# A change to a kernel

A Trainium2 kernel in raw Bass. Each change is traced through the code before it is run; then its result is given, and at the end why.

## The inputs

From the reference program:

~~~python
D_MODEL = 1024
BATCH = 1
SEQ = 256
DEPTH = 2
DEC_BATCH = 1
DEC_SEQ = 512
PAST_LEN = 128
N_MIXERS = 2
D_FF = 2816
FFN_RESIDUAL_WEIGHT = 0.5
CONV_WIDTH = 31
CONV_HALF = CONV_WIDTH // 2
N_HEADS = 8
QK_NOPE_DIM = 128
QK_ROPE_DIM = 64
V_HEAD_DIM = 128
Q_LORA_RANK = 384
KV_LORA_RANK = 256
ROPE_THETA = 10000.0
Q_BLOCK = 128
NORM_EPS = 1e-6
kernel_name = 'hybrid_conformer_mla_encoder'
_drawn_inputs = setup_inputs
def setup_inputs(seed: int = 0) -> dict:
    key = jax.random.key(seed)
    ks = iter(jax.random.split(key, 64))
    def w(shape, fan_in):
        return jax.random.normal(next(ks), shape, jnp.float32) * fan_in ** -0.5
    def g(n):
        return 1.0 + 0.01 * jax.random.normal(next(ks), (n,), jnp.float32)
    def b(n):
        return 0.01 * jax.random.normal(next(ks), (n,), jnp.float32)
    p = {}
    p['x_prompt'] = jax.random.normal(next(ks), (BATCH, SEQ, D_MODEL), jnp.float32)
    p['x_sample'] = jax.random.normal(next(ks), (DEC_BATCH, DEC_SEQ, D_MODEL), jnp.float32)
    def add_ffn(prefix):
        p[prefix + '_pre_g'] = g(D_MODEL)
        p[prefix + '_w_gate'] = w((D_MODEL, D_FF), D_MODEL)
        p[prefix + '_w_up'] = w((D_MODEL, D_FF), D_MODEL)
        p[prefix + '_w_down'] = w((D_FF, D_MODEL), D_FF)
        p[prefix + '_post_g'] = g(D_MODEL)
    add_ffn('l0_ffn1')
    p['l0_mix_pre_g'] = g(D_MODEL)
    p['l0_conv_w_pw1'] = w((D_MODEL, 2 * D_MODEL), D_MODEL)
    p['l0_conv_b_pw1'] = b(2 * D_MODEL)
    p['l0_conv_w_dw'] = w((CONV_WIDTH, D_MODEL), CONV_WIDTH)
    p['l0_conv_b_dw'] = b(D_MODEL)
    p['l0_conv_ln_g'] = g(D_MODEL)
    p['l0_conv_ln_b'] = b(D_MODEL)
    p['l0_conv_w_pw2'] = w((D_MODEL, D_MODEL), D_MODEL)
    p['l0_conv_b_pw2'] = b(D_MODEL)
    p['l0_mix_post_g'] = g(D_MODEL)
    add_ffn('l0_ffn2')
    add_ffn('l1_ffn1')
    p['l1_mix_pre_g'] = g(D_MODEL)
    p['l1_mla_w_dq'] = w((D_MODEL, Q_LORA_RANK), D_MODEL)
    p['l1_mla_q_norm_g'] = g(Q_LORA_RANK)
    p['l1_mla_w_uq'] = w((Q_LORA_RANK, N_HEADS * (QK_NOPE_DIM + QK_ROPE_DIM)), Q_LORA_RANK)
    p['l1_mla_w_dkv'] = w((D_MODEL, KV_LORA_RANK + QK_ROPE_DIM), D_MODEL)
    p['l1_mla_kv_norm_g'] = g(KV_LORA_RANK)
    p['l1_mla_w_uk'] = w((KV_LORA_RANK, N_HEADS * QK_NOPE_DIM), KV_LORA_RANK)
    p['l1_mla_w_uv'] = w((KV_LORA_RANK, N_HEADS * V_HEAD_DIM), KV_LORA_RANK)
    p['l1_mla_w_o'] = w((N_HEADS * V_HEAD_DIM, D_MODEL), N_HEADS * V_HEAD_DIM)
    p['l1_mix_post_g'] = g(D_MODEL)
    add_ffn('l1_ffn2')
    return p
def setup_inputs(seed=0):
    import zlib
    import numpy as np
    out = dict(_drawn_inputs(seed))
    spreads = {}
    factors = {'l0_ffn1_pre_g': 7.749,
     'l0_ffn1_post_g': 8.0,
     'l0_mix_pre_g': 7.321,
     'l0_conv_b_pw1': 4.33,
     'l0_conv_ln_g': 5.233,
     'l0_conv_ln_b': 4.063,
     'l0_mix_post_g': 7.168,
     'l0_ffn2_pre_g': 8.0,
     'l0_ffn2_post_g': 8.0,
     'l1_ffn1_pre_g': 8.0,
     'l1_ffn1_post_g': 8.0,
     'l1_mix_pre_g': 8.0,
     'l1_mla_q_norm_g': 8.0,
     'l1_mla_kv_norm_g': 8.0,
     'l1_mix_post_g': 64.0,
     'l1_ffn2_pre_g': 64.0,
     'l1_ffn2_post_g': 64.0,
     'l0_conv_b_dw': 4.219,
     'l0_conv_b_pw2': 3.575}
    for name, (base, spread) in spreads.items():
        noise = np.random.default_rng([zlib.crc32(name.encode()), seed]).standard_normal(out[name].shape)
        drawn = base * np.exp(spread * noise) if base else spread * noise
        out[name] = __import__('jax').numpy.asarray(drawn.astype(out[name].dtype))
    for name, factor in factors.items():
        out[name] = (out[name] * factor).astype(out[name].dtype)
    return out
~~~

## The kernel

This version passes the check below. Parts that the changes do not touch are left out, as marked.

~~~python
from contextlib import ExitStack
from itertools import count
import concourse.bass as bass
from concourse import mybir
F32 = mybir.dt.float32
F32R = mybir.dt.float32r
I32 = mybir.dt.int32
ALU = mybir.AluOpType
ACT = mybir.ActivationFunctionType
AX_X = mybir.AxisListType.X
P = 128
D_MODEL = 1024
KT = D_MODEL // P
D_FF = 2816
PROMPT, SAMPLE = 256, 512
TOK = PROMPT + SAMPLE
TILES = TOK // P
HALF = TOK // 2
WIDE = 512
EPS = 1e-6
SUBS = ("ffn", "conv", "ffn", "ffn", "mla", "ffn")
# ... lines 22 to 41 left out
PHASES = 4
# ... lines 43 to 46 left out
OUT_N = FAR + SAMPLE // PHASES
IN_N = OUT_N + STEPS - 1
NEAR, PHASE_TOK = PROMPT // PHASES, TOK // PHASES
GROUPS = PHASES * len(SPREAD_CHUNKS)
LATE = 6
HEADS = 8
NOPE, ROPE, VDIM = 128, 64, 128
Q_RANK, KV_RANK = 384, 256
QT, KVT = Q_RANK // P, KV_RANK // P
LAT = QT + KVT + 1
KV_COLS = KV_RANK + ROPE
PAIRS = HEADS // 2
# ... lines 59 to 64 stand in the diff
    return ROOT_GAIN / factor / float(count) ** 0.5
def root_eps(factor=1.0):
    return EPS * (ROOT_GAIN / factor) ** 2
def factor(b):
    return 0.5 if SUBS[b] == "ffn" else 1.0
# ... lines 70 to 72 left out
QN_UNIT, KV_UNIT = (3, 9, 11, 13), (8, 10, 12, 14)
UNIT0, SLOT, LOADED, UNIT, SUM_NO = [], [], [], {}, {}
def place_units():
    for b, kind in enumerate(SUBS):
        UNIT0.append(len(SLOT))
        free, turn = [list(range(4)), list(range(4, 8))], 0
        def group(names, loaded=4, after=(0, 1, 2, 3)):
            slots = free[turn % 2]
# ... lines 81 to 114 left out
def row_unit(b, c, h=0):
    if SUBS[b] == "ffn":
        return UNIT["row", b, c // 2 * 2, h]
    return UNIT0[b] + (2 * KT if SUBS[b] == "conv" else 15) + c
# ... lines 119 to 124 left out
PRE_ROW, POST_ROW, PW2_ROW, Q_ROW, KV_ROW, ROWS = 0, 6, 12, 13, 14, 15
PRODUCTS7 = (("A11", "B11"), ("S2", "T2"), ("A12", "B21"), ("S3", "T3"), ("S1", "T1"), ("A22", "T4"), ("S4", "B22"))
PAIR_UNIT = {"B11": (0, 0), "B21": (0, 1), "T3": (1, 0), "B22": (1, 1), "T1": (2, 0), "T2": (2, 1), "T4": (3, 0)}
PAIR_BANKS = ((0, 1, 2), (3, 6, 7))
# ... lines 129 to 140 left out
Q_KEYS = [(0, PROMPT) if t < 2 else (PROMPT, SAMPLE) for t in range(TILES)]
# ... lines 142 to 147 left out
        self.lat, self.lat_turn = {}, {}
# ... lines 149 to 156 left out
    def add(self, us, *step):
        self.steps.append(step)
        self.clock += us
    def free(self, unit, *event):
        self.freed[unit] = event
        self.free_at[unit] = self.clock
# ... lines 163 to 179 left out
def plan():
    s = Plan()
    def up(b, c, half, middle=()):
# ... lines 183 to 364 left out
    for b, kind in enumerate(SUBS):
# ... lines 366 to 414 left out
        else:
# ... lines 416 to 450 left out
            for t in range(TILES):
# ... lines 452 to 456 left out
                if t == 1:
                    s.weights(until=UNIT0[b] + KV_UNIT[0])
                if t in (2, 4):
                    s.add(1.6, "proj", 0, (t - 2) // 2)
            s.add(0.45, "rope_turn", 5)
            for i in range(2, 6):
                s.add(1.0, "proj", 0, i)
# ... lines 464 to 469 left out
                n, t, h = next(early)
                down(b, n, t, h, next(placed))
            for n in range(QK + 2):
# ... lines 473 to 486 stand in the diff
                    early_down()
                if n >= 2:
                    s.add(0.4, "probs_turn", n - 2)
                if n >= 5 and n % 2 == 1:
                    s.add(0.6, "value", (n - 5) // 2)
                    if n == 5 + 2 * (3 * (HEADS - 1) - 1):
                        for i in range(4, 7):
                            s.free(UNIT0[b] + i, "attention", 3 * (HEADS - 1))
# ... lines 495 to 497 left out
            s.free(UNIT0[b] + 7, "attention", QK // 2)
            for n, t, h in early:
                down(b, n, t, h, next(placed))
            s.weights(until=row_unit(b, 7))
# ... lines 502 to 505 left out
def trunk(nc, x_in, weights, vectors, rows, rope_in, spread_in, bias_in, ident_in, y_out, x_kept):
    work = plan()
    with ExitStack() as ctx:
        place, spot = [(nc.sbuf_base + 31) // 32 * 32], {}
# ... lines 510 to 516 left out
        def over(name, shape, offset, dt=F32):
            return nc.alloc_sbuf_tensor_at(name, shape, dt, offset=offset)
# ... lines 519 to 528 left out
        g_post = sbuf("g_post", [P, D_MODEL])
        act_out = sbuf("act_out", [P, 2, WIDE])
# ... lines 531 to 533 left out
        rope = sbuf("rope", [P, TILES, 2, ROPE])
# ... lines 535 to 538 left out
        spare = (place[0] + 31) // 32 * 32
        room = nc.sbuf_usable_end - spare
# ... lines 541 to 551 left out
        blank = over("blank", [P, 2 * P], spot["hid"])
        cin = over("cin", [P, CIN_SLOTS, D_MODEL], spot["y"])
        co = over("co", [P, KT, TOK], spot["hid"])
        pacc = over("pacc", [P, 2, CONV_OUT], spare)
        spread_w_at = (spare + 2 * CONV_OUT * 4 + 31) // 32 * 32
        spread_w = over("spread_w", [P, 2, SPREAD * GROUP], spread_w_at)
        spread_at = spread_w_at + 2 * SPREAD * GROUP * 4
        late_spread_w = over("late_spread_w", [P, GROUPS - LATE, SPREAD * GROUP], spot["xn"])
        out_bias = over("out_bias", [P, GROUPS], spread_at)
        phased = [over(f"phased{i}", [P, PHASES, IN_N], spot[n]) for i, n in enumerate(("g_pre", "g_post"))]
        tap_out = [t[:, 0:CONV_OUT] for t in (y[:, 4, :], y[:, 5, :], junk)]
        xh = over("xh", [P, 2, D_MODEL], spare)
        zs = over("zs", [P, 2, KT, P], spare + 2 * D_MODEL * 4)
        lat_tok = over("lat_tok", [P, TILES, Q_RANK + KV_RANK], spare)
        lat = over("lat", [P, 2, LAT, TOK], spot["y"], F32R)
        lat_g = over("lat_g", [P, Q_RANK + KV_RANK], spot["hid"] + 4 * TOK * 4)
        qn = over("qn", [P, 2, 2, TOK], spot["hid"] + 4 * TOK * 4, F32R)
# ... lines 569 to 577 stand in the diff
               over("pt0_lo", [P, KEYS, 2 * P], spot["w_stage"] + 7 * D_MODEL * 4, F32R)],
# ... lines 579 to 585 stand in the diff
        pre_loaded, post_loaded, lat_g_loaded = sem("pre_loaded"), sem("post_loaded"), sem("lat_g_loaded")
        w_loaded = [sem(f"w_loaded{s}") for s in range(RING)]
        w_rounded, w_split = sem("w_rounded"), sem("w_split")
        up_full, act_done, prod_done, h_hi, up_done = (
            sem(n) for n in ("up_full", "act_done", "prod_done", "h_hi", "up_done"))
        out_full, y_done, y_sq, y_gain, x_done, x_sq = (
            sem(n) for n in ("out_full", "y_done", "y_sq", "y_gain", "x_done", "x_sq"))
# ... lines 593 to 612 left out
        proj_full, proj_hi, proj_done = sem("proj_full"), sem("proj_hi"), sem("proj_done")
# ... lines 614 to 616 left out
        pv_full, o_hi, o_done, stored = sem("pv_full"), sem("o_hi"), sem("o_done"), sem("stored")
        def cols(half):
            return slice(half * HALF, (half + 1) * HALF)
        def toks(t):
            return slice(t * P, (t + 1) * P)
# ... lines 622 to 654 left out
        def wait_free(engine, u):
# ... lines 656 to 666 left out
            elif what == "proj":
                engine.wait_ge(proj_full, n)
            else:
                engine.wait_ge(pv_full, n)
        def qr(h, i, rows_, cols_):
            return xn[rows_, i, h + 1, cols_] if h + 1 < HEADS else qr7[i][rows_, cols_]
# ... lines 673 to 679 stand in the diff
            def places(i):
                even = [(xn[0:ROPE, i, 1:8:2, toks(t)], (0, 4))]
                odd = [(xn[ROPE:P, i, 2:7:2, toks(t)], (0, 3)), (qr7[i][ROPE:P, toks(t)].rearrange(
                    "p (a n) -> p a n", a=1), (3, 1))]
# ... lines 684 to 707 left out
        def _(sp):
            def row(to, n, loaded):
                sp.dma_start(to, rows[n:n + 1, :].broadcast_to([P, D_MODEL])).then_inc(loaded, 16)
            def load(u):
                sp.dma_start(w_stage[:, SLOT[u], :], weights[WHERE[u]]).then_inc(w_loaded[SLOT[u]], 16)
            def load_x(t):
                sp.dma_start(x[:, t, :], x_in[toks(t), :]).then_inc(x_loaded[t], 16)
# ... lines 715 to 741 left out
            row(g_pre[:, :], PRE_ROW, pre_loaded)
# ... lines 743 to 754 left out
            row(g_post[:, :], POST_ROW, post_loaded)
            sp.dma_start(vec[:, :], vectors).then_inc(vec_loaded, 16)
            sp.dma_start(rope[:, :, :, :], rope_in).then_inc(rope_loaded, 16)
            load(6)
# ... lines 759 to 765 stand in the diff
                        sp.wait_ge(y_gain, TILES * b)
                        row(g_post[:, :], POST_ROW + b, post_loaded)
                    if u == middle and kind != "mla" and b + 1 < len(SUBS):
                        sp.wait_ge(xn_ready, TILES * (b + 1))
                        row(g_pre[:, :], PRE_ROW + b + 1, pre_loaded)
                if u == UNIT0[1] + 12:
                    sp.wait_ge(pair_done, 4 * (CHUNKS - PLAIN) // 2)
                    sp.dma_start(out_bias[:, :], bias_in).then_inc(bias_loaded, 16)
                    load_spread(0)
                    load_spread(1)
                if u == UNIT0[2]:
                    sp.wait_ge(y_done, work.out_start[1] + 2 * TILES)
                    row(g_pre[:, :], PRE_ROW + 2, pre_loaded)
                if u == UNIT0[4] + LATENT_W:
                    sp.wait_ge(out_full, work.out_end[3])
                    sp.dma_start(lat_g[:, 0:Q_RANK], rows[Q_ROW:Q_ROW + 1, 0:Q_RANK].broadcast_to([P, Q_RANK])
                                 ).then_inc(lat_g_loaded, 16)
                    sp.dma_start(lat_g[:, Q_RANK:], rows[KV_ROW:KV_ROW + 1, 0:KV_RANK].broadcast_to([P, KV_RANK])
                                 ).then_inc(lat_g_loaded, 16)
                wait_free(sp, u)
                if u == row_unit(4, 7):
                    row(g_pre[:, :], PRE_ROW + 5, pre_loaded)
                load(u)
                if u == UNIT0[1] + 15:
                    for r in range(PHASES):
                        send(3, r)
                elif u == row_unit(1, 1):
                    load_spread(2)
                    load_spread(3)
                elif u == row_unit(1, 3):
# ... lines 796 to 800 left out
                elif u == row_unit(1, 7):
# ... lines 802 to 810 left out
            for t in range(TILES - 1):
                sp.wait_ge(x_done, norm_no(5, t) + 1)
                sp.dma_start(y_out[toks(t), :], x[:, t, :]).then_inc(stored, 16)
            for h in range(2):
                sp.wait_ge(x_done, norm_no(5, TILES - 1) + 1 + h)
                sp.dma_start(y_out[toks(TILES - 1), half_row(h)], x[:, TILES - 1, half_row(h)]).then_inc(stored, 16)
            sp.wait_ge(stored, 16 * (TILES + 1))
        @block.gpsimd
        def _(pool):
            done = [0, 0]
            for kind, *at in work.steps:
# ... lines 822 to 825 left out
                if kind == "rope_q" and at[0] < 4:
# ... lines 827 to 829 left out
                    for h in (2 * at[0], 2 * at[0] + 1):
                        other = own_rows(h + 1)
                        for i in range(2):
# ... lines 833 to 835 left out
                            pool.memset(qr(h, i, other, slice(0, TOK)).bitcast(F32), 0.0).then_inc(blanks, 1)
                elif kind == "split":
# ... lines 838 to 845 left out
                    pool.tensor_tensor(w_lo[:, s, 0:n], w_stage[:, s, 0:n], w_hi[:, s, 0:n].bitcast(F32),
                                       ALU.subtract).then_inc(w_split, 1)
                elif kind == "sums":
# ... lines 849 to 853 left out
                    pool.tensor_tensor(t12[:, 0:WIDE], b2[:, 0:WIDE], b1[:, 0:WIDE], ALU.subtract).then_inc(w_sum, 1)
                    pool.wait_ge(w_sum, n + 1)
                    pool.tensor_tensor(t12[:, WIDE:], b2[:, WIDE:], t12[:, 0:WIDE], ALU.subtract).then_inc(w_sum, 1)
                    pool.tensor_tensor(b2[:, 0:WIDE], b2[:, WIDE:], b2[:, 0:WIDE], ALU.subtract).then_inc(w_sum, 1)
                    pool.wait_ge(w_sum, n + 2)
                    pool.tensor_tensor(t4[:, 0:WIDE], b1[:, WIDE:], t12[:, WIDE:], ALU.subtract).then_inc(w_sum, 1)
                elif kind == "gain":
# ... lines 861 to 864 left out
                    if t == 0:
                        pool.wait_ge(post_loaded, 16 * (b + 1))
                    pool.tensor_tensor(y[:, t, :], y[:, t, :], g_post[:, :], ALU.mult).then_inc(y_gain, 1)
# ... lines 868 to 883 left out
                elif kind == "back":
                    t, = at
                    for i in range(2):
                        k = slice(4 * i, 4 * i + 4)
                        pool.wait_ge(ln_hi, 2 * t + i + 1)
                        pool.tensor_tensor(xn[:, 1, k, toks(t)], zs[:, t % 2, k, :], xn[:, 0, k, toks(t)].bitcast(F32),
                                           ALU.subtract).then_inc(ln_done, 1)
        @block.tensor
        def _(pe):
            def mm3(out, a, m, start, stop):
                pe.matmul(out, a[0], m[0], start=start, stop=False)
                pe.matmul(out, a[0], m[1], start=False, stop=False)
                return pe.matmul(out, a[1], m[0], start=False, stop=stop)
# ... lines 897 to 900 left out
            def both(t, k, c):
                return [t[:, i, k, c] for i in range(2)]
            def unit(u, c0, n):
                return [t[:, SLOT[u], c0:c0 + n] for t in (w_hi, w_lo)]
            def flat(s0, s1, c0, n):
                return [t[:, s0:s1, :].rearrange("p a n -> p (a n)")[:, c0:c0 + n] for t in (w_hi, w_lo)]
            def up(b, c, half, part, q):
                bank, u, r = 2 * (q % 2), column_unit(b, c), q - work.up_start[b]
# ... lines 909 to 916 left out
                for k in range(4 * part, 4 * part + 4):
                    for g in range(2):
                        mm = mm3(ps[:, bank + g, 0:HALF], unit(u + g, k * P, P), both(xn, k, cols(half)),
                                 k == 0, k == KT - 1)
                if part == 1:
                    mm.then_inc(up_full, 1)
            def winograd(b, c, g, i, m):
# ... lines 924 to 936 left out
                for k in range(4):
                    mm = mm3(ps[:, PAIR_BANKS[g][i % 3], 0:HALF], unit(u + unit_, column * WIDE + k * P, P),
                             [input_block(a, j, k) for j in range(2)], k == 0, k == 3)
                mm.then_inc(pair_full, 1)
            def down(b, n, t, h, j, d):
                c0, nc_ = blocks(b)[n]
                last = n == len(blocks(b)) - 1
                if SUBS[b] == "ffn":
                    if t == 0:
                        pe.wait_ge(w_split, row_unit(b, c0 + nc_ - 1, h) + 1)
# ... lines 947 to 953 stand in the diff
                    pe.wait_ge(ln_done, 2 * t + n + 1)
                else:
                    pe.wait_ge(o_done, 3 * (c0 + nc_ - 1) + t // 2 + 1)
# ... lines 957 to 965 left out
                for k in range(nc_):
                    if SUBS[b] == "mla" and (t, h) == (0, 0):
                        pe.wait_ge(w_split, row_unit(b, c0 + k) + 1)
                    if SUBS[b] == "ffn" and t in (0, 3) and h == 0:
# ... lines 970 to 973 left out
                    if SUBS[b] == "ffn":
                        src, w = both(hid, k, toks(t)), unit(row_unit(b, c0 + k, h), k % 2 * WIDE, WIDE)
                    else:
                        src, w = both(xn, c0 + k, toks(t)), unit(row_unit(b, c0 + k), h * WIDE, WIDE)
                    mm = mm3(ps[:, out_bank(b, last, j), :], src, w, k == 0, k == nc_ - 1)
                mm.then_inc(out_full, 1)
            def turn(b, t):
                no = norm_no(b, t)
                pe.wait_ge(xn_ready, no + 1)
                for i in range(2):
                    if t in (2, 4) and b > 0:
                        pe.wait_ge(y_done, work.out_end[b - 1] - (2 if t == 2 else 0))
                    elif t in (0, 1) and no > 0:
                        pe.wait_ge(turn_done, 2 * (no - 1) + i + 1)
                    elif t in (3, 5):
                        pe.wait_ge(turn_done, 2 * (no - 2) + i + 1)
                    for k in range(4):
                        mm = pe.transpose(ps[:, turn_bank(t) + i, k * P:(k + 1) * P],
                                          y[:, t, (4 * i + k) * P:(4 * i + k + 1) * P], ident[:, :])
                    mm.then_inc(turn_full, 1)
                if b == 0 and t < 3:
                    keep_busy(0, (5, 3, 2)[t], blank)
            def taps(c, r, g):
# ... lines 997 to 1002 left out
                for m in range(STEPS):
                    mm = pe.matmul(ps[:, 6 + r // 2, r % 2 * 2 * P:r % 2 * 2 * P + OUT_N],
                                   spread_of(g)[:, m * P:(m + 1) * P],
                                   phased[g // PHASES % 2][:, r, m:m + OUT_N], start=m == 0, stop=m == STEPS - 1)
                mm.then_inc(taps_full, 1)
            def stats(t):
# ... lines 1009 to 1015 left out
                for k in range(KT):
# ... lines 1017 to 1021 left out
                    if k in CHAINED_CHUNKS:
                        src = co[:, k, toks(t)] if t < 2 else co[:, k, PROMPT + t - 2:TOK:PHASES]
                    elif t < 2:
                        pe.transpose(out, co[:, k, (2 * t + 1) * PHASE_TOK - NEAR:(2 * t + 1) * PHASE_TOK + NEAR], ident[:, :])
                        out, src = out[0:NEAR, :], co[:, k, 2 * t * PHASE_TOK:2 * t * PHASE_TOK + NEAR]
                    else:
                        src = co[:, k, (t - 2) * PHASE_TOK + NEAR:(t - 1) * PHASE_TOK]
                    mm = pe.transpose(out, src, ident[:, :])
                mm.then_inc(ln_full, 1)
            def back(t):
                base = LN_BANKS[t % 3]
                for i in range(2):
                    pe.wait_ge(ln_xh, 2 * t + i + 1)
                    for k in range(4 * i, 4 * i + 4):
                        mm = pe.transpose(ps[:, base + i, k % 4 * P:(k % 4 + 1) * P],
                                          xh[:, t % 2, k * P:(k + 1) * P], ident[:, :])
                    mm.then_inc(ln_back, 1)
                if t == 0:
                    keep_busy(4, 10)
            def latent(which, t, i):
                pe.wait_ge(turn_done, 2 * norm_no(4, t + 1))
                pe.wait_ge(w_split, UNIT0[4] + (3 if which == "q" else 7))
# ... lines 1044 to 1048 left out
                for k in range(KT):
                    w = flat(0, 3, k * n, n) if which == "q" else flat(4, 8, k * n, n)
                    mm = mm3(ps[:, i % 4, 0:n], both(xn, k, toks(t)), w, k == 0, k == KT - 1)
                mm.then_inc(lat_full, 1)
            def lat_turn(which, t):
                pe.wait_ge(lat_done, work.lat[which, t] + 1)
# ... lines 1055 to 1059 left out
                bank, c0 = lat_bank(which, t), 0 if which == "q" else Q_RANK
                for k in range(3):
                    src = key_tok[t] if c0 + k * P == Q_RANK + KV_RANK else lat_tok[:, t, c0 + k * P:c0 + (k + 1) * P]
                    mm = pe.transpose(ps[:, bank, k * P:(k + 1) * P], src, ident[:, :])
                mm.then_inc(lat_turn_full, 1)
            def rope_q(t):
                pe.wait_ge(lat_turned, work.lat_turn["q", t] + 1)
                pe.wait_ge(w_split, UNIT0[4] + 8)
# ... lines 1068 to 1071 left out
                for k in range(QT):
                    mm = mm3(ps[:, t % 2, :], both(lat, k, toks(t)), flat(4, 8, KT * KV_COLS + k * WIDE, WIDE),
                             k == 0, k == QT - 1)
                mm.then_inc(rq_full, 1)
            def rope_turn(t):
                if t >= 2:
                    pe.wait_ge(qr_done, t - 1)
                keep_busy(6 + t % 2, {0: 9, 5: 12}.get(t, 0))
                pe.wait_ge(rq_done, t + 1)
                for p in range(PAIRS):
                    mm = pe.transpose(ps[:, 6 + t % 2, p * P:(p + 1) * P], act_out[:, t % 2, p * P:(p + 1) * P],
# ... lines 1083 to 1089 stand in the diff
                    pe.wait_ge(lat_done, 11 + no)
                    pe.wait_ge(lat_turned, work.lat_turn["q", 3 * no + 2] + 1)
                else:
                    pe.wait_ge(proj_done, no - 1)
                    pe.wait_ge(lat_turned, 2 * TILES)
                if i < 2:
                    u = UNIT0[4] + QN_UNIT[p]
                    pe.wait_ge(w_split, u + 1)
                    for k in range(QT):
                        mm = mm3(ps[:, bank, 0:HALF], unit(u, k * 2 * P + e, P), both(lat, k, cols(i)),
                                 k == 0, k == QT - 1)
                elif i < 4:
                    u = UNIT0[4] + KV_UNIT[p]
                    pe.wait_ge(w_split, u + 1)
                    for k in range(KVT):
                        mm = mm3(ps[:, bank, 0:HALF], unit(u, k * 4 * P + e, P), both(lat, QT + k, cols(i - 2)),
# ... lines 1106 to 1121 stand in the diff
                    pe.wait_ge(qr_done, TILES)
                else:
                    pe.wait_ge(s_exp, n - 1)
                out, ks = ps[:, n % 2, 0:nk], slice(k0, k0 + nk)
                mm3(out, [qn[:, h % 2, i, toks(t)] for i in range(2)],
                    [keys_of(h, i)[:, ks] for i in range(2)], True, False)
                mm3(out, [qr(h, i, slice(0, P), toks(t)) for i in range(2)], [lat[:, i, LAT - 1, ks] for i in range(2)],
                    False, True).then_inc(s_full, 1)
            def probs_turn(n):
# ... lines 1131 to 1134 left out
                for k in range(nk // P):
                    mm = pe.transpose(ps[:, 4 + n % 2, k * P:(k + 1) * P], probs[:, n % 3, k * P:(k + 1) * P],
                                      ident[:, :])
                mm.then_inc(pt_full, 1)
            def value(j):
# ... lines 1140 to 1147 stand in the diff
                    mm = mm3(ps[:, 6 + j % 2, 0:2 * P], [values_of(h, i)[:, k0 // P + k, :] for i in range(2)],
                             [pt[j % 2][i][:, k, :] for i in range(2)], k == 0, k == nk // P - 1)
                mm.then_inc(pv_full, 1)
            pe.wait_ge(blank_ready, 1)
# ... lines 1152 to 1185 left out
        def _(act):
            def split(u):
# ... lines 1188 to 1192 left out
                act.activation(w_hi[:, s, 0:n], w_stage[:, s, 0:n], ACT.Copy).then_inc(w_rounded, 1)
            def up(b, c, half, part, q):
                if part == 0:
                    return
                bank = 2 * (q % 2)
# ... lines 1198 to 1203 left out
                else:
                    act.activation(act_out[:, q % 2, 0:HALF], ps[:, bank, 0:HALF], ACT.Silu).then_inc(act_done, 1)
# ... lines 1206 to 1210 left out
            def winograd(b, c, g, i, m):
                no = m // 2
                if i == 0:
# ... lines 1214 to 1216 left out
                    act.activation(first_p[:, :], ps[:, PAIR_BANKS[g][0], 0:HALF], ACT.Copy).then_inc(pair_first, 1)
                elif i in (2, 4, 5, 6):
# ... lines 1219 to 1223 left out
                    else:
                        act.wait_ge(pair_prod, 4 * no + o + 1)
                        act.activation(hid[:, 0, hid_chunk(c) + chunk, cols(half)], ps[:, PAIR_BANKS[1][i % 3], 0:HALF],
                                       ACT.Copy).then_inc(pair_hi, 1)
            def block_sum(b, n):
                i, part = SUM_STEPS[n]
                if part == "s":
                    act.wait_ge(sum_step, 16 * FFNS.index(b) + n + 1)
                    act.activation(sums[i][:, 0], raw_sums[i][:, 1], ACT.Copy).then_inc(sum_hi, 1)
            def spill(b, t):
                act.wait_ge(xn_ready, norm_no(b, t) + 1)
                act.dma_start(x_kept[toks(t), :], x[:, t, :]).then_inc(spilled, 16)
            def reload(b):
                act.wait_ge(pair_full, 7 * work.pairs[b, CHUNKS - 2, 1] + 4)
                for t in range(TILES):
                    act.dma_start(x[:, t, :], (x_kept if b > 0 else x_in)[toks(t), :]).then_inc(x_loaded[t], 16)
            squares = [(x_loaded[0], 0)]
            def squared(ins, done, n):
                ins.then_inc(done, 1)
# ... lines 1243 to 1264 left out
            def turn(b, t):
                for i in range(2):
                    act.wait_ge(turn_full, 2 * norm_no(b, t) + i + 1)
                    act.activation(xn[:, 0, 4 * i:4 * i + 4, toks(t)], ps[:, turn_bank(t) + i, :].rearrange(
                        "p (a n) -> p a n", a=4), ACT.Copy).then_inc(turn_hi, 1)
# ... lines 1270 to 1286 left out
            def back(t):
                base = LN_BANKS[t % 3]
                for i in range(2):
# ... lines 1290 to 1292 left out
                    for k in range(4 * i, 4 * i + 4):
                        ins = act.activation(zs[:, t % 2, k, :], ps[:, base + i, k % 4 * P:(k % 4 + 1) * P],
                                             ACT.Silu, bias=v("ln_b", k), scale=v("ln_g", k))
                    ins.then_inc(ln_act, 1)
                    act.wait_ge(ln_act, 2 * t + i + 1)
                    act.activation(xn[:, 0, 4 * i:4 * i + 4, toks(t)], zs[:, t % 2, 4 * i:4 * i + 4, :], ACT.Copy
                                   ).then_inc(ln_hi, 1)
            def latent(which, t, i):
                n = Q_RANK if which == "q" else KV_RANK
# ... lines 1302 to 1305 left out
            def lat_turn(which, t):
                k0, bank = 0 if which == "q" else QT, lat_bank(which, t)
                act.wait_ge(lat_turn_full, work.lat_turn[which, t] + 1)
                act.activation(lat[:, 0, k0:k0 + 3, toks(t)], ps[:, bank, 0:3 * P].rearrange(
                    "p (a n) -> p a n", a=3), ACT.Copy).then_inc(lat_hi, 1)
            def rope_turn(t):
                act.wait_ge(rq_turn_full, t + 1)
                for e, (hi, _) in enumerate(rope_places(t)):
                    for to, (p0, n) in hi:
# ... lines 1315 to 1331 stand in the diff
                if n >= 3:
                    act.wait_ge(pt_full, n - 2)
                act.activation(probs[:, n % 3, 0:nk], ps[:, n % 2, 0:nk], ACT.Exp, bias=soft[:, 1, n % 3:n % 3 + 1],
                               scale=SCALE, accum_out=soft[:, 2, n % 3:n % 3 + 1]).then_inc(s_exp, 1)
            def probs_turn(n):
                nt, j = Q_KEYS[n % 6][1] // P, n // 2
# ... lines 1338 to 1340 left out
                act.activation(pt[j % 2][0][:, 0:nt, n % 2 * P:(n % 2 + 1) * P], ps[:, 4 + n % 2, 0:nt * P].rearrange(
                    "p (a n) -> p a n", a=nt), ACT.Copy).then_inc(pt_hi, 1)
            def value(j):
                act.wait_ge(pv_full, j + 1)
                q0 = j % 3 * 2 * P
                act.activation(xn[:, 0, j // 3, q0:q0 + 2 * P], ps[:, 6 + j % 2, 0:2 * P], ACT.Copy).then_inc(o_hi, 1)
            vec_waited = False
            for kind, *at in work.steps:
                if kind == "up" and SUBS[at[0]] == "conv" and not vec_waited:
# ... lines 1350 to 1396 left out
        def _(dve):
            steps = [0]
            dve.memset(blank[:, :], 0.0).then_inc(blank_ready, 1)
            def stepped(ins):
                steps[0] += 1
                ins.then_inc(newton, 1)
# ... lines 1403 to 1626 left out
            def chain(c, j):
# ... lines 1628 to 1637 left out
                else:
                    dve.wait_ge(tap_done, CHAINED[c] + j)
                    ins = dve.scalar_tensor_tensor(taps_sum(), halves(tap_in(chunk, j)), w, taps_sum(), ALU.mult, ALU.add)
                ins.then_inc(tap_done, 1)
            def convolved(c):
# ... lines 1643 to 1645 left out
                for to, n, a, f in ((0, PROMPT, 0, 0), (PROMPT, PART - SEG, 0, SEG), (PROMPT + PART - SEG, PART, 1, 0)):
# ... lines 1647 to 1651 left out
                    ins = dve.scalar_tensor_tensor(out, one, v("b_dw", chunk), two, ALU.add, ALU.add)
                ins.then_inc(conv_done, 1)
            def stats(t):
# ... lines 1655 to 1665 left out
                for i in range(2):
                    dve.tensor_scalar(xh[:, t % 2, half_row(i)], ps[:, base + i, :], c[0], c[7],
                                      ALU.subtract, ALU.mult).then_inc(ln_xh, 1)
            parts = [0]
            def roped(ins):
                parts[0] += 1
                ins.then_inc(rope_part, 1)
            def lat_norm(which, t):
# ... lines 1674 to 1676 left out
                src = ps[:, i % 4:i % 4 + 2, :]
# ... lines 1678 to 1690 left out
                for j in range(2):
                    ins = dve.scalar_tensor_tensor(lat_tok[:, t + j, c0:c0 + n], src[:, j, 0:n], both_c[j][7],
                                                   lat_g[:, c0:c0 + n], ALU.mult, ALU.mult)
                    if not q:
# ... lines 1695 to 1698 left out
                        ins = dve.tensor_tensor(keys[:, t + j, :].rearrange("p (o n) -> p o n", o=2), a, b_, ALU.add)
                    ins.then_inc(lat_done, 1)
            def lat_turn(which, t):
                k0, bank = 0 if which == "q" else QT, lat_bank(which, t)
                dve.wait_ge(lat_hi, work.lat_turn[which, t] + 1)
                dve.tensor_tensor(lat[:, 1, k0:k0 + 3, toks(t)], ps[:, bank, 0:3 * P].rearrange("p (a n) -> p a n", a=3),
                                  lat[:, 0, k0:k0 + 3, toks(t)].bitcast(F32), ALU.subtract).then_inc(lat_turned, 1)
            def rope_q(t):
                at = ROPE // 2
                src = ps[:, t % 2, :].rearrange("p (h n) -> p h n", h=HEADS)
                tmp = act_out[:, t % 2, :].rearrange("p (h n) -> p h n", h=HEADS)
                def table(which, f, n):
                    return rope[:, t, which:which + 1, f:f + n].broadcast_to([P, HEADS, n])
# ... lines 1712 to 1714 left out
                roped(dve.tensor_tensor(tmp[:, :, 0:at], src[:, :, at:], table(1, 0, at), ALU.mult))
                roped(dve.tensor_tensor(tmp[:, :, at:], src[:, :, 0:at], table(1, at, at), ALU.mult))
                dve.wait_ge(rope_part, parts[0])
                roped(dve.tensor_tensor(src, src, table(0, 0, ROPE), ALU.mult))
                dve.wait_ge(rope_part, parts[0])
                dve.tensor_tensor(tmp, src, tmp, ALU.add).then_inc(rq_done, 1)
            def rope_turn(t):
                dve.wait_ge(qr_hi, t + 1)
                for e, places in enumerate(rope_places(t)):
                    for (hi, (p0, n)), (lo, _) in zip(*places):
# ... lines 1725 to 1741 stand in the diff
                dve.tensor_reduce(soft[:, 0, s:s + 1], ps[:, n % 2, 0:nk], AX_X, ALU.max).then_inc(s_max, 1)
                dve.wait_ge(s_max, n + 1)
                dve.tensor_scalar(soft[:, 1, s:s + 1], soft[:, 0, s:s + 1], -SCALE, None, ALU.mult).then_inc(s_nmax, 1)
# ... lines 1745 to 1751 left out
            def probs_turn(n):
                nt, j = Q_KEYS[n % 6][1] // P, n // 2
                dve.wait_ge(pt_hi, n + 1)
                to = [pt[j % 2][i][:, 0:nt, n % 2 * P:(n % 2 + 1) * P] for i in range(2)]
                dve.tensor_tensor(to[1], ps[:, 4 + n % 2, 0:nt * P].rearrange("p (a n) -> p a n", a=nt),
                                  to[0].bitcast(F32), ALU.subtract).then_inc(pt_done, 1)
            def value(j):
                q0 = j % 3 * 2 * P
                dve.wait_ge(o_hi, j + 1)
                dve.tensor_tensor(xn[:, 1, j // 3, q0:q0 + 2 * P], ps[:, 6 + j % 2, 0:2 * P],
                                  xn[:, 0, j // 3, q0:q0 + 2 * P].bitcast(F32), ALU.subtract).then_inc(o_done, 1)
# ... lines 1763 to 1842 left out
    for kind, pre in WEIGHT_SETS:
# ... lines 1844 to 1909 left out
    rope = np.stack([np.concatenate([cos, cos], 1), np.concatenate([-sin, sin], 1)], 1)
    rope = rope.reshape(TILES, P, 2, ROPE).transpose(1, 0, 2, 3)
# ... lines 1912 to 1924 left out
~~~

## The check

Each version is built for the chip and then run in the instruction-level simulator with its race detector on. The run must end, and the outputs must be finite and agree with the reference within bounds. A version can fail by a data race, a semaphore race, a deadlock, NaN or inf, wrong values, a read of memory that it has not written, or a refusal by the build. The simulator fills memory that was never written with NaN and refuses most reads of bytes that still belong to an earlier tile.

## Change 1, to the kernel above

~~~diff
--- before.py
+++ after.py
@@ -59,6 +59,13 @@
 SCALE = float(NOPE + ROPE) ** -0.5
 KEYS = SAMPLE // P
 QK = 6 * HEADS
+VALUES = (4, 5, 6)
+def proj_no(h, i):
+    return 11 * (h // 2) + (7 if h % 2 else 0) + i
+def proj_slots(h):
+    if h % 2 == 0:
+        return [(h, VALUES[2])] + ([(h + 1, i) for i in range(4)] if h + 1 < HEADS else [])
+    return [(h + 1, i) for i in range(6)] if h + 1 < HEADS else []
 SEED = float(0x5F3759DF - (1 << 31))
 ROOT_GAIN = 1024.0 / 27.0
 def square_scale(count, factor=1.0):
@@ -473,14 +480,11 @@
                 h, i = n // 6, n % 6
                 if n < QK:
                     s.add(1.1, "score", n)
-                    if h + 1 < HEADS:
-                        s.add(1.2, "proj", h + 1, i)
-                        p = (h + 1) // 2
-                        if (h + 1) % 2 == 1:
-                            if i == 1:
-                                s.free(UNIT0[b] + QN_UNIT[p], "proj", 6 * (h + 1) + 2)
-                            if i == 5:
-                                s.free(UNIT0[b] + KV_UNIT[p], "proj", 6 * (h + 1) + 6)
+                    if i < len(proj_slots(h)):
+                        h_, i_ = proj_slots(h)[i]
+                        s.add(1.2, "proj", h_, i_)
+                        if h_ % 2 == 1 and i_ in (1, 3):
+                            s.free(UNIT0[b] + (QN_UNIT if i_ == 1 else KV_UNIT)[h_ // 2], "proj", proj_no(h_, i_) + 1)
                 if 1 <= n <= QK:
                     s.add(0, "divide", n - 1)
                 if n >= QK - 6:
@@ -569,9 +573,12 @@
         keys = over("keys", [P, TILES + 2, P], spot["hid"] + 4 * TOK * 4 + 2 * TOK * 4)
         kn = over("kn", [P, 2, 2, TOK], spot["w_hi"] + 4 * D_MODEL * 4, F32R)
         val = over("val", [P, 2, 2, TILES, VDIM], spot["w_stage"] + 4 * D_MODEL * 4, F32R)
+        third_val = [over("third_val_hi", [P, TILES, VDIM], spot["rope"], F32R),
+                     over("third_val_lo", [P, TILES, VDIM], spot["act_out"], F32R)]
         last_kn = over("last_kn", [P, 2, TOK], spot["y"] + LAT * TOK * 4, F32R)
-        last_val = [over("last_val_hi", [P, TILES, VDIM], spot["y"] + (LAT + 2) * TOK * 4, F32R),
-                    over("last_val_lo", [P, TILES, VDIM], spot["act_out"], F32R)]
+        last_val = [over("last_val_hi", [P, TILES, VDIM], spot["g_post"], F32R),
+                    over("last_val_lo", [P, TILES, VDIM],
+                         spare + 3 * SAMPLE * 4 + 2 * KEYS * 2 * P * 4, F32R)]
         qr7 = [over("qr7_hi", [P, TOK], spot["g_pre"], F32R), over("qr7_lo", [P, TOK], spot["junk"], F32R)]
         probs = over("probs", [P, 3, SAMPLE], spare)
         pt = [[over("pt0_hi", [P, KEYS, 2 * P], spot["w_hi"] + 7 * D_MODEL * 4, F32R),
@@ -579,7 +586,8 @@
               [over("pt1_hi", [P, KEYS, 2 * P], spare + 3 * SAMPLE * 4, F32R),
                over("pt1_lo", [P, KEYS, 2 * P], spare + 3 * SAMPLE * 4 + KEYS * 2 * P * 4, F32R)]]
         assert room >= max(spread_at - spare + GROUPS * 4, 4 * D_MODEL * 4,
-                           TILES * (Q_RANK + KV_RANK) * 4, 3 * SAMPLE * 4 + 2 * KEYS * 2 * P * 4), room
+                           TILES * (Q_RANK + KV_RANK) * 4,
+                           3 * SAMPLE * 4 + 2 * KEYS * 2 * P * 4 + TILES * VDIM * 4), room
         ps = ctx.enter_context(nc.psum_tensor("ps", [P, 8, WIDE], F32))
         x_loaded = [sem(f"x_loaded{t}") for t in range(TILES)]
         vec_loaded, ident_loaded, rope_loaded = sem("vec_loaded"), sem("ident_loaded"), sem("rope_loaded")
@@ -673,7 +681,11 @@
         def keys_of(h, i):
             return last_kn[:, i, :] if h == HEADS - 1 else kn[:, h % 2, i, :]
         def values_of(h, i):
-            return last_val[i][:, :, :] if h == HEADS - 1 else val[:, h % 2, i, :, :]
+            if h == HEADS - 1:
+                return last_val[i][:, :, :]
+            return third_val[i][:, :, :] if h % 3 == 2 else val[:, h % 3, i, :, :]
+        def projected_values(bank, e):
+            return ps[:, bank, :].rearrange("p (a h n) -> p a h n", a=2, h=2)[:, :, e, :]
         def own_rows(h):
             return slice(h % 2 * ROPE, (h % 2 + 1) * ROPE)
         def rope_places(t):
@@ -759,7 +771,7 @@
             load(7)
             for u in [i for i in range(RING, UNITS) if LOADED[i]]:
                 for b, kind in enumerate(SUBS):
-                    middle = UNIT0[b] + (KV_UNIT[1] if kind == "mla" else 9)
+                    middle = row_unit(4, 7) if kind == "mla" else UNIT0[b] + 9
                     if kind == "conv":
                         continue
                     if u == middle and b > 0:
@@ -947,7 +959,7 @@
                 elif j == 0 and SUBS[b] == "conv":
                     pe.wait_ge(w_split, row_unit(b, c0 + nc_ - 1) + 1)
                 if SUBS[b] == "mla" and (n, t, h) == (0, 0, 0):
-                    pe.wait_ge(proj_done, 6 * HEADS)
+                    pe.wait_ge(proj_done, proj_no(HEADS - 1, 3) + 1)
                 if SUBS[b] == "ffn":
                     pass
                 elif SUBS[b] == "conv":
@@ -1083,7 +1095,8 @@
                                       ident[:, :])
                 mm.then_inc(rq_turn_full, 1)
             def proj(h, i):
-                no, bank, p, e = 6 * h + i, 2 + i % 2, h // 2, h % 2 * P
+                no = proj_no(h, i)
+                bank, p, e = 2 + no % 2, h // 2, h % 2 * P
                 if no == 4:
                     keep_busy(0, 5)
                 if no < 2:
@@ -1106,16 +1119,16 @@
                                  k == 0, k == KVT - 1)
                 else:
                     u = UNIT0[4] + KV_UNIT[p]
-                    for t in range(4) if i == 4 else range(4, 6):
+                    for j in range(2):
                         for k in range(KVT):
-                            mm = mm3(ps[:, bank, t % 4 * P:(t % 4 + 1) * P], both(lat, QT + k, toks(t)),
-                                     unit(u, k * 4 * P + 2 * P + e, P), k == 0, k == KVT - 1)
+                            mm = mm3(ps[:, bank, j * 2 * P:(j + 1) * 2 * P], both(lat, QT + k, toks(2 * (i - 4) + j)),
+                                     unit(u, k * 4 * P + 2 * P, 2 * P), k == 0, k == KVT - 1)
                 mm.then_inc(proj_full, 1)
             def score(n):
                 h, t = n // 6, n % 6
                 k0, nk = Q_KEYS[t]
                 if t == 0:
-                    pe.wait_ge(proj_done, 6 * h + 4)
+                    pe.wait_ge(proj_done, proj_no(h, 4))
                     pe.wait_ge(blanks, 2 * h + 2)
                 if n < 2:
                     pe.wait_ge(rq_done, 5 + n)
@@ -1140,8 +1153,8 @@
                 h = j // 3
                 k0, nk = Q_KEYS[2 * (j % 3)]
                 pe.wait_ge(pt_done, 2 * j + 2)
-                if j % 3 == 0:
-                    pe.wait_ge(proj_done, 6 * h + 6)
+                if j % 6 == 0:
+                    pe.wait_ge(proj_done, proj_no(h, VALUES[2]) + 1)
                 if j >= 2:
                     pe.wait_ge(o_done, j - 1)
                 for k in range(nk // P):
@@ -1315,17 +1328,18 @@
                         ins = act.activation(to, turned_pairs(t, e, p0, n), ACT.Copy)
                 ins.then_inc(qr_hi, 1)
             def proj(h, i):
-                no, bank = 6 * h + i, 2 + i % 2
+                no = proj_no(h, i)
+                bank = 2 + no % 2
                 act.wait_ge(proj_full, no + 1)
                 if i < 2:
-                    to, src = qn[:, h % 2, 0, cols(i)], ps[:, bank, 0:HALF]
+                    ins = act.activation(qn[:, h % 2, 0, cols(i)], ps[:, bank, 0:HALF], ACT.Copy)
                 elif i < 4:
-                    to, src = keys_of(h, 0)[:, cols(i - 2)], ps[:, bank, 0:HALF]
+                    ins = act.activation(keys_of(h, 0)[:, cols(i - 2)], ps[:, bank, 0:HALF], ACT.Copy)
                 else:
-                    t0, nt = (0, 4) if i == 4 else (4, 2)
-                    to = values_of(h, 0)[:, t0:t0 + nt, :]
-                    src = ps[:, bank, 0:nt * P].rearrange("p (a n) -> p a n", a=nt)
-                act.activation(to, src, ACT.Copy).then_inc(proj_hi, 1)
+                    for e in range(2):
+                        ins = act.activation(values_of(h + e, 0)[:, 2 * (i - 4):2 * (i - 3), :],
+                                             projected_values(bank, e), ACT.Copy)
+                ins.then_inc(proj_hi, 1)
             def score(n):
                 nk = Q_KEYS[n % 6][1]
                 act.wait_ge(s_nmax, n + 1)
@@ -1725,17 +1739,17 @@
                         ins = dve.tensor_tensor(lo, turned_pairs(t, e, p0, n), hi.bitcast(F32), ALU.subtract)
                 ins.then_inc(qr_done, 1)
             def proj(h, i):
-                no, bank = 6 * h + i, 2 + i % 2
+                no = proj_no(h, i)
+                bank = 2 + no % 2
                 dve.wait_ge(proj_hi, no + 1)
-                if i < 2:
-                    to, src = [qn[:, h % 2, j, cols(i)] for j in range(2)], ps[:, bank, 0:HALF]
-                elif i < 4:
-                    to, src = [keys_of(h, j)[:, cols(i - 2)] for j in range(2)], ps[:, bank, 0:HALF]
+                if i < 4:
+                    to = [qn[:, h % 2, j, cols(i)] if i < 2 else keys_of(h, j)[:, cols(i - 2)] for j in range(2)]
+                    ins = dve.tensor_tensor(to[1], ps[:, bank, 0:HALF], to[0].bitcast(F32), ALU.subtract)
                 else:
-                    t0, nt = (0, 4) if i == 4 else (4, 2)
-                    to = [values_of(h, j)[:, t0:t0 + nt, :] for j in range(2)]
-                    src = ps[:, bank, 0:nt * P].rearrange("p (a n) -> p a n", a=nt)
-                dve.tensor_tensor(to[1], src, to[0].bitcast(F32), ALU.subtract).then_inc(proj_done, 1)
+                    for e in range(2):
+                        to = [values_of(h + e, j)[:, 2 * (i - 4):2 * (i - 3), :] for j in range(2)]
+                        ins = dve.tensor_tensor(to[1], projected_values(bank, e), to[0].bitcast(F32), ALU.subtract)
+                ins.then_inc(proj_done, 1)
             def score(n):
                 nk, s = Q_KEYS[n % 6][1], n % 3
                 dve.wait_ge(s_full, n + 1)
~~~

### Trace

1. Hunks in order.
 - Constants: `VALUES`, `proj_no`, `proj_slots` renumber the MLA projections.
 - Plan: score steps take `proj_slots(h)`; QN/KV units are freed at odd heads' i=1 and i=3.
 - Buffers: `third_val` goes over `rope` and `act_out`; `last_val` moves to `g_post` and to spare bytes; the `room` assert grows.
 - `values_of` becomes three-way, and `projected_values` is new.
 - SP loader: `middle` for mla becomes `row_unit(4, 7)`, which moves the `g_post` reload.
 - PE: the `down` wait, `proj` numbering and banks, 256-column value matmuls, and the `score` and `value` waits.
 - ACT and DVE `proj`: two value copies or subtracts per step.

2. Does the numbering match issue order? Even h gives 11*(h//2)+i for i=0..6; odd h gives +7+i for i=0..3. The opening issues (0,0..5), numbers 0..5. Head 0 slots are (0,6),(1,0..3), numbers 6..10. Head 1 slots are (2,0..5), numbers 11..16. Head 6 gives (6,6),(7,0..3), numbers 39..43, and head 7 gives none. There are 44 steps, strictly increasing, so `proj_full`, `proj_hi` and `proj_done` count correctly.

3. Waits. `score` at t=0 waits `proj_no(h, 4)`: 4 for h=0, 11 for h=1, 37 for h=6 and 44 for h=7. Each covers that head's (h,3). `value` waits at `j % 6 == 0`, that is at even h, for `proj_no(h,6)+1`: 7 for h=0 and 40 for h=6; the odd head's values come from the same steps. (h,6) is issued at n=6h and value 3h at n=6h+5, so no cycle forms. `down` waits for 44, which equals the total.

4. Banks: `2 + no % 2` with `proj_done >= no - 1` means step no-2 has been evacuated, and that step had the same bank. Numbers 2 and 3 fall under the same rule. Closed.

5. Value matmul. Each j writes 256 columns at j*256 in one 512-column bank. Group j=0 is finished before j=1 starts, so the second start flag clears bits only; the Trainium skill's PSUM page says data stays. The moving slice `k*4P+2P` of width 2P holds even then odd head values, matching the old `+e`. `projected_values` splits (a=2, h=2, n=128) and picks head e: [P,2,128] against rows 2(i-4):2(i-3), i=4..6, six tiles. Shapes agree.

6. Value buffer reuse. Heads 0,1,2,3,4,5,6,7 use val0, val1, third, val0, val1, third, val0, last. Step (2,4) at n=10 writes head 3 over head 0; head 0's values are j=0..2, issued at n=5,7,9. Step (4,4) at n=22 overwrites val1 (last read at n=15) and third (last read j=8 at n=21). Step (6,4) at n=34 overwrites val0 (last read at n=27). ACT waits `proj_full`, whose matmul follows those reads on PE, and matmuls complete in program order. Closed.

7. `third_val` is first written by step 15. `act_out` was last read by the `rope_turn` transposes, and `rope` by DVE `rope_q`, both before `score` 0 and its later projections. PE's `rope_turn` waits `rq_done`, which carries the DVE reads into PE's order. Closed.

8. Space: the new term is 6144 + 8192 + 3072 = 17408 bytes from `spare`. Whether `room` reaches it depends on left-out sizes, so no total can be formed. `last_val_lo` occupies 14336..17408; `lat_tok` ends at 15360 and was read by earlier PE transposes.

9. Now `g_post`. `last_val_hi` is [P,6,128], 3072 bytes at the start of `g_post`, written by ACT in steps (6,4..6) at n=34..36 and read by PE in values 21, 22, 23. When is `g_post` reloaded? At `u == middle` the loader does `sp.wait_ge(y_gain, TILES * b)`, here 24, then `row(g_post[:, :], POST_ROW + b, post_loaded)`. `y_gain` 24 is met by the gains of blocks 0..3, before attention, so it orders nothing here. And `wait_free(sp, u)` stands after this block, so unit `row_unit(4, 7)`'s own wait comes only after the `g_post` DMA is issued.

10. What does the queue position give then? SP has passed `wait_free` for the previous unit, `row_unit(4, 6)`. The plan frees units 4..6 with `"attention", 3 * (HEADS - 1)`, that is pv_full 21, and only unit 7 with `QK // 2`, that is 24. `place_units` is left out, so which row unit takes slot 7 needs an argument. `row(g_pre, PRE_ROW + 5)` follows `wait_free` of `row_unit(4, 7)` and overwrites `qr7_hi`, which scores up to n=47 read. Score 47 comes after value 20 (n=45) on PE, so pv_full 21 would not protect it. In the passing code, therefore, that unit's wait must be the 24 one, on slot 7. `row_unit(4, 6)` then sits elsewhere and waits at most for 21.

11. So the `g_post` DMA may start once pv_full reaches 21. Value 21 needs the probabilities of scores 42 and 43, and values 22 and 23 need scores 44..47; all three read `last_val[0]` after that point with no wait on `post_loaded` and none by SP on them. Value 23 runs at n=51 in the schedule, well after value 20. The DMA writes bytes 0..3071 of `g_post` while PE reads them. Nothing orders the pair.

12. Could another semaphore close it? The only SP waits between are `wait_free` of earlier units and `y_gain` 24; the other special cases between name other units. In the old text `last_val_hi` lay in `y`, so `g_post` was free during attention; the new placement removes that.

13. Remaining: QN frees at (odd,1) and KV frees at (odd,3) follow the last use of each unit, since even values finish at (even,6), earlier. Two ACT copies followed by one increment on the last are in order on that engine.

14. Weighing: the `g_post` reload against `last_val_hi` is an unordered write and read on every schedule, so the race detector should stop here. Wrong values would be its consequence. An assert on `room` is possible but unsupported by printed lines. The forecast is a data race.

Verdict before the run: it fails with a data race (chance of passing: 7 in 100).

### Result

The version failed with a data race.

~~~text
RaceCondition: Single-core race (core 0)
READ(last_val_hi_99) without proper synchronization with prior op WRITE(g_post_57) that updates post_loaded to 80, but this READ only waited on post_loaded >= 64. The prior op is SDMA packets on HWDGE queue of SP (qSPDynamicHW) engines 0,1,2,3,4,5,6,7,8,9,10,11,12,13,14,15 (#346 on engine 0).
Prior Instruction I-719 :  SP DMACopy wait:S[y_gain]>=24 out=[dt.float32@g_post_57_set:[[1024, 128], [1, 1024]]] in=[dt.float32@rows_set+10240:[[0, 128], [1, 1024]]] queue=qSPDynamicHW mode=Copy oob_is_err=True cce_op=AluOpType.bypass single_packet=False ant_dge_precooked=True  update:S[post_loaded]+=16
Current Instruction I-16260 :  PE Matmult wait:S[o_done]>=20 out=[dt.float32@ps_set+3584:[[4096, 128], [1, 256]]] in=[dt.float32r@pt1_hi_106_set:[[1024, 128], [1, 256]], dt.float32r@last_val_hi_99_set:[[768, 128], [1, 128]]] start_tensor_calc=True stop_tensor_calc=False tile_size=(128, 128) tile_position=(0, 0) 
~~~

## Trying a fix

Steps 9 to 11 found this: I-719 is the `g_post` reload, waiting only for `y_gain` 24 and raising `post_loaded` to 80. I-16260, with `o_done` 20, is value 21 reading `last_val_hi`, ordered only after 64. The reload must wait for all 24 values.

~~~diff
--- before.py
+++ after.py
@@ -777,4 +777,6 @@
                     if u == middle and b > 0:
                         sp.wait_ge(y_gain, TILES * b)
+                        if kind == "mla":
+                            sp.wait_ge(pv_full, QK // 2)
                         row(g_post[:, :], POST_ROW + b, post_loaded)
                     if u == middle and kind != "mla" and b + 1 < len(SUBS):
~~~

`pv_full` reaches `QK // 2`, 24, only after value 23, the last reader of `last_val_hi`, so the reload follows every read. The gain still finds `post_loaded` at 80. The new risk is a deadlock if attention needed a later load, but unit `row_unit(4, 7)` likely waits for 24 already. A hidden overlap of `last_val_lo` with a left-out buffer above `spare` remains possible. A pass is likely. Chance of passing: 86 in 100.

The patched version passed the check.

The run confirms that the race is gone; the version was not run on a chip. The added wait cures the fault, since the refill of `g_post` now follows value 23. The row could instead go beside the `g_pre` row after `wait_free(sp, u)`, if that left-out wait is for 24, as the forecast guessed.

## Why change 1 failed

The deciding rule, from the code and the message: bytes that two tensors share may be refilled for one only when the refill is ordered after the last read of the other. Before the change `last_val_hi` stood at `spot["y"] + (LAT + 2) * TOK * 4`, so `g_post` carried no values.

A chip could be harmed: the refill can overwrite head 7's values before PE has read them, and by the Trainium skill's DMA page a DMA engine waits on no semaphore itself, so the wait must stand on the issuing sequencer ahead of the DMA.

The trace in hindsight. Steps 9 to 11 decided it.

Step 11 is false in "Value 23 runs at n=51 in the schedule": `for n in range(QK + 2)` ends at n = 49, where value 22 falls, so value 23 belongs to the left-out lines after the loop. The finding stands without it. Step 12's "lay in `y`" is not supported either: the old offset is (6 + 2) * 768 * 4 = 24576 bytes past the start of `y`, which is inside `lat`, and the length of `y` is not printed. What counts there is that the old place was not `g_post`.

Step 10 rested on `place_units`, which is left out; that slot 7 carries the 24 wait was inferred from `qr7_hi`, and that `row_unit(4, 6)` waits at most for 21 is inferred too. The patched version has its own wait for 24 ahead of the refill, so its pass settles neither.

Step 8's doubt about `room` is settled: the failing version built and ran, with 6144 + 8192 + 3072 = 17408 bytes.

To carry over. When a change lays a tensor over a buffer that a DMA refills later, check that the refill is ordered after that tensor's last read, by a wait on that read or on something that comes after it. Where one branch starts the refill and the guarding wait stands lower in the same loop body, read the order of those lines.
